# A change to a kernel

A Trainium2 kernel in raw Bass. Each change is traced through the code before it is run; then its result is given, and at the end why.

## The inputs

From the reference program:

~~~python
D_MODEL = 2048
BATCH = 1
SEQ = 256
DEPTH = 1
HEAD_DIM = 128
SB_HEADS = D_MODEL // (2 * HEAD_DIM)
RET_HEADS = D_MODEL // (2 * HEAD_DIM)
SB_WIDTH = SB_HEADS * HEAD_DIM
RET_WIDTH = RET_HEADS * HEAD_DIM
MIX_WIDTH = SB_WIDTH + RET_WIDTH
IN_WIDTH = 4 * SB_WIDTH + 4 * RET_WIDTH
Q_BLOCK = 128
RET_CHUNK = 128
ROPE_BASE = 10000.0
EPS = 1e-6
DEPTH_2 = 2
N_MEM = 256
SC_WIDTH = 1024
SC_KERNEL = 3
SSD_HEADS = 32
SSD_HEAD_DIM = 64
SSD_WIDTH = SSD_HEADS * SSD_HEAD_DIM
SSD_STATE = 128
SSD_GROUPS = 4
SSD_CONV = 4
SSD_CHUNK = 128
SSD_CONV_DIM = SSD_WIDTH + 2 * SSD_GROUPS * SSD_STATE
DT_MIN = 0.001
DT_MAX = 0.1
MLA_HEADS = 16
MLA_Q_RANK = 768
MLA_KV_RANK = 512
MLA_NOPE = 128
MLA_ROPE = 64
MLA_V = 128
MLA_WIDTH = MLA_HEADS * MLA_V
ROPE_THETA = 10000.0
MEM_HEADS = 4
MEM_HEAD_DIM = 128
MEM_WIDTH = MEM_HEADS * MEM_HEAD_DIM
EVEN_SPLITS = (SC_WIDTH, SC_WIDTH, SC_WIDTH, SC_WIDTH,
               SSD_WIDTH, SSD_CONV_DIM, SSD_HEADS, MEM_WIDTH, MEM_WIDTH)
def setup_inputs(seed=0):
    out = dict(first_inputs(seed))
    for name, value in second_inputs(seed + 1).items():
        if name != "x":
            out[name + "_2"] = value
    return out
def setup_inputs(seed=0):
    import zlib
    import numpy as np
    out = dict(_drawn_inputs(seed))
    spreads = {}
    factors = {'norm_gain': 3.391,
     'sb_q_gain': 8.0,
     'sb_k_gain': 8.0,
     'ret_norm_gain': 7.405,
     'mem_norm_w_2': 8.0,
     'ssd_conv_b_2': 7.192,
     'mem_k0_2': 4.096,
     'mem_v0_2': 3.28,
     'norm1_w_2': 6.436,
     'mla_q_norm_w_2': 8.0,
     'mla_kv_norm_w_2': 8.0,
     'mem_k1_2': 3.47,
     'mem_v1_2': 2.791}
    for name, (base, spread) in spreads.items():
        noise = np.random.default_rng([zlib.crc32(name.encode()), seed]).standard_normal(out[name].shape)
        drawn = base * np.exp(spread * noise) if base else spread * noise
        out[name] = __import__('jax').numpy.asarray(drawn.astype(out[name].dtype))
    for name, factor in factors.items():
        out[name] = (out[name] * factor).astype(out[name].dtype)
    return out
~~~

## The kernel

This version passes the check below. Parts that the changes do not touch are left out, as marked.

~~~python
from contextlib import ExitStack
import numpy as np
import concourse.bass as bass
from concourse import mybir
F32 = mybir.dt.float32
F32R = mybir.dt.float32r
I32 = mybir.dt.int32
ALU = mybir.AluOpType
ACT = mybir.ActivationFunctionType
AX = mybir.AxisListType.X
NP = 128
S = 256
KT = 16
HD = 128
D_MODEL = KT * NP
EPS = 1e-6
MASKED = -1.0e30
SLOTS, HIGH_SLOTS = 7, 5
AHEAD = 3
SETS = 2
# ... lines 21 to 34 left out
VEC, NVEC = layout(("c", 16), ("norm_gain", 16), ("b_ada", 48), ("ret_gain", 8), ("sb_q_gain", 1), ("sb_k_gain", 1),
# ... lines 36 to 38 left out
CON, NCON = layout(("ones", 128), ("ident", 128), ("rot64", 128), ("dup", 128), ("rotdup", 128), ("mask", 384),
                   ("inv_freq", 1))
CON1, NCON1 = layout(("neg_tri", 128), ("neg_ones", 128), ("rot128", 128), ("strict", 384), ("rel", 384),
                     ("cos", 256), ("sin", 256), ("log_gamma", 8))
SBQ, SBK, SBV, SBZ, RTQ, RTK, RTV, RTZ = (8 * i for i in range(8))
MEM_RAW, FIRST_CON, FIRST_WORK = 32, 64, 72
# ... lines 45 to 50 stand in the diff
Y3 = [24 + 2 * k for k in range(16)]
SCB, SCC, SCV, SCZ, SSZ, XS, SSB, SSC, MQ, MZ = 0, 8, 16, 24, 32, 48, 64, 68, 72, 76
XDT, DTP, SS_BUF, CUM, CONV_ACC, CONV_E, SCOL = 0, 16, 16, 22, 24, 28, 80
QT, KVT, CT, ZC, KR = 0, 24, 24, 56, 80
ANGLE, C_SQ, C_RS, C_H, ROPE_T = 36, 34, 44, 46, 68
NTILE = 81
# ... lines 57 to 73 stand in the diff
class Link:
    def __init__(self, eng, sem):
        self.eng, self.sem, self.n = eng, sem, 0
    def __call__(self, ins):
        self.n += 1
        ins.then_inc(self.sem, 1)
        self.eng.wait_ge(self.sem, self.n)
def at(start, n):
# ... lines 82 to 87 stand in the diff
    return src
def build(nc, io):
    with ExitStack() as ctx:
# ... lines 91 to 100 left out
        def sem(name):
            return ctx.enter_context(nc.semaphore(name))
        raw = sb("raw", [NP, SLOTS, 1024])
        w_lo = sb("w_lo", [NP, SLOTS, 1024], F32R, place=top[0] - SLOTS * 4096)
        w_hi = sb("w_hi", [NP, HIGH_SLOTS, 1024], F32R)
        xT = sb("xT", [NP, KT, S])
        kv_place = top[0]
        memkv = sb("memkv", [NP, 16, S])
        xA = sb("xA", [NP, KT, 2 * S], F32R)
        p_place = top[0]
        P = sb("P", [NP, NTILE, S])
        W = sb("W", [NP, 2048])
        vec = sb("vec", [NP, NVEC])
        con = sb("con", [NP, NCON])
# ... lines 115 to 117 left out
        col = sb("col", [NP, 24])
        def in_p(tile):
            return p_place + tile * S * 4
        mem_raw = P[:, MEM_RAW:MEM_RAW + KT, :]
        xM = sb("xM", [NP, KT, 2 * S], F32R, place=in_p(0))
# ... lines 123 to 131 left out
        hA, cqH, kvH, yMH = (x[:, :, 0:S] for x in (xA, xQ, xK, yM))
        lA, cqL, kvL, yML = (x[:, :, S:2 * S] for x in (xA, xQ, xK, yM))
        cum_hi = sb("cum_hi", [NP, S], F32R, place=in_p(CUM + 1))
        cum_lo = sb("cum_lo", [NP, S], F32R)
        ident_r = sb("ident_r", [NP, SSD_HEADS], F32R, place=in_p(SCOL) + 200 * 4)
        pos_i = sb("pos_i", [NP, S], I32, place=in_p(ANGLE + 6))
        psG = ctx.enter_context(nc.psum_tensor("psG", [NP, 2 * SETS, 512], F32))
        psH = ctx.enter_context(nc.psum_tensor("psH", [NP, 4, 512], F32))
        def V(name, i=0, n=1):
            return vec[:, at(VEC[name] + i, n)]
        def C(name, n=NP, rows=slice(0, NP)):
            return con[rows, CON[name]:CON[name] + n]
        def C1(name, n=NP):
            return con1[:, CON1[name]:CON1[name] + n]
# ... lines 146 to 151 stand in the diff
        loaded = {n: sem("loaded_" + n) for n in ("x", "vec", "con", "con1", "pos", "late")}
        mem_loaded = [sem(f"mem_loaded{i}") for i in range(4)]
        ada_loaded = [sem(f"ada_loaded{i}") for i in range(len(ADA_RING))]
        ada_used, stored = sem("ada_used"), sem("stored")
        act_step, dve_step = sem("act_step"), sem("dve_step")
        q = {n: sem(n) for n in (
# ... lines 158 to 164 stand in the diff
            "rp_red rp_tab rk_rot rk_done rq_rot rq_done cn_sq cn_ss cn_rs cn_h cn_hi cn_lo "
            "ml_s ml_mx ml_p ml_pn ml_t ml_pt ml_o ml_y zc_done m3_y m3_hi m3_lo f3_y f3_hi f3_lo fin_y"
        ).split()}
        def set_of(g, b):
            return SETS * ((g.b0 + b) % SETS)
# ... lines 170 to 182 left out
        def norm_ready(n):
            return lambda tiles: (q["nm_lo"], 16 * n + tiles)
        def heads_of_kv(col0, heads, kk):
            def src(block, chunk):
                w = io["w_ukv"][kk * NP * chunk:kk * NP * chunk + kk * NP, :].rearrange("(k p) (h n) -> p k h n", p=NP, n=256)
                h0 = heads * block + col0 // 256
                return w[:, :, h0:h0 + heads, col0 % 256:col0 % 256 + NP]
            return src
        h1 = dict(x=from_a, ready=norm_ready(1))
        def early(k0):
            return dict(x=lambda k: xA[:, k0 + k, :], ready=lambda tiles: (q["nm_lo"], 16 + k0 + tiles), adds=k0 > 0, per=8)
# ... lines 194 to 203 stand in the diff
        G_SBV0, G_SBV = (Gemm(8, 2, columns(w_in, 2048, 512, 2, row0=k0 * NP), cols=512, kk=2, tokens=copy_tokens(SBV),
                              **early(k0)) for k0 in (0, 8))
        G_RTV = Gemm(KT, 2, columns(w_in, 6144, 512, 2), cols=512, kk=2, tokens=copy_tokens(RTV), **h1)
        G_SBZ = Gemm(KT, 4, columns(w_in, 3072), dst=into(SBZ), **h1)
# ... lines 208 to 211 left out
        G_DT = Gemm(KT, 1, columns(w_in0, 9216, NP, 8), dst=lambda b: P[0:32, DTP:DTP + 1, :], cols=NP, kk=8, rows=32,
                    bias=vec[0:32, VEC["dt_bias"]:VEC["dt_bias"] + 1], **h2)
# ... lines 214 to 222 left out
        G_OUT0 = Gemm(28, 8, columns(io["w_out0"], 0), from_p(Y2),
                      ready=lambda tiles: (q["f2_lo"], tiles // 4), pair=True)
# ... lines 225 to 230 left out
        G_UQ = Gemm(6, 12, columns(io["w_uq"], 0, kk=3), lambda k: xQ[:, k, :], dst=into(QT), kk=3, pair=True,
                    ready=lambda tiles: (q["cn_lo"], tiles))
        from_k = dict(by_tile=True, x=lambda k: xK[:, k, :], ready=lambda tiles: (q["cn_lo"], 6 + tiles))
        G_UK = [Gemm(4, 2, heads_of_kv(1024 * u, 2, 4), **from_k,
                     dst=lambda b, u=u: P[:, KVT + 8 * u + 4 * b:KVT + 8 * u + 4 * b + 3:2, :]) for u in range(4)]
# ... lines 236 to 240 left out
        G_OUT1 = Gemm(20, 8, columns(io["w_out1"], 0), lambda k: from_p(Y3)(k) if k < KT else yM[:, k - KT, :],
                      ready=lambda tiles: (q["f3_lo"], tiles // 4) if tiles <= KT else (q["m3_lo"], 1), pair=True)
        ORDER = [*G_MEM, G_SBQK0, G_RTQK0, G_SBV0, G_SBQK, G_SBV, G_RTQK, G_RTV, G_SBZ, G_RTZ, G_OUT,
# ... lines 244 to 246 left out
        for i, g in enumerate(ORDER):
            if i:
                before = ORDER[i - 1]
# ... lines 250 to 253 left out
        CHUNKS = [(g, b, c) for g in ORDER for b, c in g.order]
        BLOCKS = [(g, b) for g in ORDER for b in range(g.blocks)]
# ... lines 256 to 258 left out
        PLACE, LOADS = {}, []
        for j, (kind, n) in enumerate(ITEMS):
            by_tile = CHUNKS[n][0].by_tile
            LOADS.append((LOADS[j - SLOTS] if j >= SLOTS else 0) + (CHUNKS[n][0].kk if by_tile else 1))
            PLACE[kind, n] = j
        ADA_SLOT = [m % len(ADA_RING) for m in range(2 * ADA_HALF)] + [m % GATE_RING for m in range(ADA_HALF)]
        ADA_BEFORE = [max([i for i in range(m) if ADA_SLOT[i] == ADA_SLOT[m]], default=None) for m in range(3 * ADA_HALF)]
        ADA_COUNT = [ADA_SLOT[:m + 1].count(ADA_SLOT[m]) for m in range(3 * ADA_HALF)]
        def arrived(eng, kind, n):
            j = PLACE[kind, n]
            eng.wait_ge(raw_loaded[j % SLOTS], 16 * LOADS[j])
        def landed(eng, g, blocks=None):
            eng.wait_ge(scalar_landed if g.by_scalar else vector_landed,
                        g.landed0 + (g.blocks if blocks is None else blocks))
        def products_done(eng, g, block=None):
# ... lines 274 to 284 stand in the diff
                kind, n = ITEMS[j]
                if j >= SLOTS:
                    sp.wait_ge(chunk_used, ITEMS[j - SLOTS][1] + 1)
                _, b, c = CHUNKS[n]
                src, out = g.src(b, c), low(n, raw).rearrange("p (k n) -> p k n", k=g.kk)
                if g.by_tile:
                    for k in range(g.kk):
# ... lines 292 to 297 stand in the diff
        def split_hi(act, n):
            arrived(act, "weight", n)
            if n >= HIGH_SLOTS:
                act.wait_ge(chunk_used, n + 1 - HIGH_SLOTS)
            nc.scalar.activation(high(n), low(n, raw), ACT.Copy).then_inc(hi_ready, 1)
        def split_lo(dve, n):
            dve.wait_ge(hi_ready, n + 1)
            nc.vector.tensor_tensor(low(n), low(n, raw), high(n), ALU.subtract).then_inc(lo_ready, 1)
        def run_split(eng, split, g, hook, hook_first, block_done):
            for i, (b, c) in enumerate(g.order):
# ... lines 308 to 310 left out
                if g.c0 + i + AHEAD < len(CHUNKS):
                    split(eng, g.c0 + i + AHEAD)
# ... lines 313 to 320 stand in the diff
            bank = set_of(g, b)
            return psG[0:g.rows, bank:bank + g.parts, half * S:half * S + S]
        def take_product(act, g, b):
            if g.residual or g.adds:
                return
            products_done(act, g, b)
            if g.tokens:
# ... lines 328 to 344 stand in the diff
                hi, lo = high(n), low(n)
                s, p = g.position(i)
                for kk in range(g.kk):
                    k = g.kk * c + kk
                    first, end = k == 0, k == g.kt - 1
                    x = g.x(k)
                    if g.tokens:
                        w = slice(kk * 512, kk * 512 + 512)
                        for h in range(2):
                            out = psG[:, bank + h, :]
                            x_hi, x_lo = x[:, h * NP:h * NP + NP], x[:, S + h * NP:S + h * NP + NP]
                            nc.tensor.matmul(out, x_hi, hi[:, w], start=first, stop=False)
# ... lines 357 to 366 stand in the diff
                        hook(s, p)
                hook(s, p + 1)
# ... lines 369 to 378 left out
        gate_3_buf = memkv[:, 0:4, :].rearrange("p t s -> p (t s)")
        def gate_buf(g):
            return tiles(SBK + 4 * (g % 2), 4)
# ... lines 382 to 388 stand in the diff
            return W[:, 1024 + t % 4 * S:1024 + t % 4 * S + S]
        def mem_p(n):
            return P[:, SCB:SCB + 2, :] if n < MEM_HEADS else W[:, 512:1024].rearrange("p (b s) -> p b s", b=2)
# ... lines 392 to 401 left out
            return QT + 3 * (n // 2) + n % 2
        block = ctx.enter_context(nc.Block())
# ... lines 404 to 415 stand in the diff
                    sp.wait_ge(q["ada_cols"], 2)
                    sp.dma_start(con1[:, :], io["con1"]).then_inc(loaded["con1"], 16)
            out = io["out"].rearrange("(t p) s -> p t s", p=NP)
            for g in range(4):
                sp.wait_ge(q["fin_y"], 4 * g + 4)
                sp.dma_start(out[:, 4 * g:4 * g + 4, :], P[:, 4 * g:4 * g + 4, :]).then_inc(stored, 16)
# ... lines 422 to 439 stand in the diff
            pool.wait_ge(q["sb_y"], 4)
            pool.wait_ge(loaded["con1"], 16)
            landed(pool, G_RTQK)
# ... lines 443 to 455 left out
            pool.dma_start(C("dup", S), io["con"][:, CON["dup"]:CON["dup"] + S]).then_inc(loaded["late"], 16)
            add_squares(3)
            landed(pool, G_OUT0)
            pool.dma_start(pos_i[:, :], io["pos"]).then_inc(loaded["pos"], 16)
            pool.dma_start(C("mask", 384), io["mask_odd"]).then_inc(loaded["late"], 16)
            add_squares(4)
        @block.scalar
        def _(act):
            f = nc.scalar.activation
            link = Link(act, act_step)
            def exp_ln_tables():
                act.add_instruction(mybir.InstLoadActFuncSet(name=nc.get_next_instruction_name(), ins=[], outs=[],
# ... lines 468 to 474 stand in the diff
                f(norm_squares(n, g).rearrange("p (t s) -> p t s", t=4), src[:, 4 * g:4 * g + 4, :], ACT.Square)\
                 .then_inc(q["nm_sq"], 1)
# ... lines 477 to 485 left out
            def norm_inverse_root(n):
                act.wait_ge(q["nm_ss"], 4 * n + 4)
                f(norm_root_of(n), psH[:, norm_bank(n), 0:S], ACT.Ln, scale=1.0 / D_MODEL, bias=EPS)\
                 .then_inc(q["nm_ln"], 1)
                act.wait_ge(q["nm_ln"], n + 1)
                f(norm_root_of(n), norm_root_of(n), ACT.Exp, scale=-0.5).then_inc(q["nm_rs"], 1)
# ... lines 492 to 498 stand in the diff
                        f(x_hi, norm_h(t), ACT.Identity, bias=shift[:, t:t + 1]).then_inc(q["nm_hi"], 1)
            def gained_hi(n, t, gain):
                f(hA[:, t, :], xT[:, t, :], ACT.Copy, scale=gain[:, t:t + 1]).then_inc(q["nm_hi"], 1)
# ... lines 502 to 522 left out
            def norm_root(dst, src, width, name, value):
                link(f(dst, src, ACT.Ln, scale=1.0 / width, bias=EPS))
                f(dst, dst, ACT.Exp, scale=-0.5).then_inc(q[name], value)
# ... lines 526 to 532 left out
            def first():
                for n in range(AHEAD):
                    split_hi(act, n)
            def run(g, hook=no_hook, hook_first=True, before_taken=lambda: None):
                def block_done(b):
                    before_taken()
                    take_product(act, g, b)
# ... lines 540 to 556 stand in the diff
            def half_norm(half, step):
                norm_hi(1, mod, range(8 * half + 3 * step, 8 * half + min(8, 3 * step + 3)))
            def early_hook(unit):
# ... lines 560 to 573 left out
            def sb_hook(n, p):
# ... lines 575 to 579 left out
                if p == 3:
                    act.wait_ge(q["sb_ssq"], n + 1)
                    f(sb_a.rearrange("p (b s) -> p b s", b=2), psH[:, BB:BC + 1, :], ACT.Ln, scale=1.0 / HD,
                      bias=EPS).then_inc(q["sb_ln"], 1)
                    act.wait_ge(q["sb_ln"], n + 1)
                    f(sb_a, sb_a, ACT.Exp, scale=-0.5).then_inc(q["sb_rs"], 1)
                if p == 9:
                    act.wait_ge(q["sb_az"], n + 1)
                    f(sb_sp, sb_sp, ACT.Exp, scale=-1.0).then_inc(q["sb_e"], 1)
                    act.wait_ge(q["sb_e"], n + 1)
                    f(sb_sp, sb_sp, ACT.Ln, bias=1.0).then_inc(q["sb_l"], 1)
# ... lines 591 to 594 left out
            act.wait_ge(loaded["con1"], 16)
            run(G_RTV, lambda b, p: sb_hook(2 + b, p), before_taken=lambda: act.wait_ge(ada_used, 3 * ADA_HALF))
            def rt_hook(n, p):
                if p == 3:
                    act.wait_ge(q["rt_rot"], n + 1)
                    for h in range(2):
                        f(rt_d[:, h * 384:h * 384 + 384], C1("rel", 384), ACT.Exp,
                          scale=con1[:, CON1["log_gamma"] + 2 * n + h:CON1["log_gamma"] + 2 * n + h + 1]).then_inc(q["rt_D"], 1)
# ... lines 603 to 812 left out
            def hi_3(g):
                act.wait_ge(q["f3_y"], g + 1)
                for u in range(2):
                    t = QT + 3 * (2 * g + u)
                    f(y_parts(Y3, 4 * g + 2 * u, 2)[0], P[:, t:t + 2, :], ACT.Copy).then_inc(q["f3_hi"], 1)
            def zc_hook(b, p):
                mla_hook(4 * b + p // 4, p % 4)
                if b == 0:
# ... lines 821 to 824 left out
                    if p == 12:
                        act.wait_ge(q["m3_y"], 1)
                        f(yMH, P[:, MQ:MQ + 4, :], ACT.Copy).then_inc(q["m3_hi"], 1)
# ... lines 828 to 854 left out
        def _(dve):
            v = nc.vector
            link = Link(dve, dve_step)
            def norm_step(n, src, gain, shift, t, t0, t1):
                lag = 2
                if t < t1:
                    if t >= 4:
                        dve.wait_ge(q["nm_lo"], 16 * n + t - 3)
                    v.scalar_tensor_tensor(out=norm_h(t), in0=src[:, t, :], scalar=gain[:, t:t + 1], in1=norm_root_of(n),
                                           op0=ALU.mult, op1=ALU.mult).then_inc(q["nm_h"], 1)
# ... lines 865 to 880 stand in the diff
                                       op0=ALU.mult, op1=ALU.subtract).then_inc(q["nm_lo"], 1)
            def gained_hook(n, gemm, gain):
# ... lines 883 to 896 left out
            def first():
# ... lines 898 to 903 left out
            def add_product(g, b, gate):
                if g.by_scalar:
                    return
                if g.copied:
# ... lines 908 to 914 stand in the diff
                        ins = v.tensor_tensor(out, out, root, ALU.mult)
                        if g.bias is not None:
# ... lines 917 to 921 left out
                if g.tokens:
                    out, bank = g.tokens(b), set_of(g, b)
                    v.tensor_tensor(out, psG[:, bank:bank + 2, :], out, ALU.add).then_inc(vector_landed, 1)
                    return
                x = g.dst(b) if g.dst else xT[:, 2 * b:2 * b + 2, :]
                for half in range(2):
                    src = product(g, b, half)
# ... lines 929 to 941 left out
            link(v.tensor_scalar(col[:, 0:1], V("sb_q_gain"), float(HD) ** -0.5, None, ALU.mult))
            def ada_add(m):
                half, k, part = ADA_ORDER[m]
                dve.wait_ge(ada_loaded[ADA_SLOT[m]], 16 * ADA_COUNT[m])
                src, out = ada_ring[ADA_SLOT[m]][:, :], ada_sum[:, part, :] if part < 2 else gate_sum[:, :]
                if k == 0 and half:
                    dve.wait_ge(q["ada_cols" if part < 2 else "gate_cols"], 1)
                if k == 0:
                    v.tensor_scalar(out, src, silc[:, k:k + 1], None, ALU.mult).then_inc(ada_used, 1)
                else:
# ... lines 952 to 959 stand in the diff
                    return x.rearrange("p (c t) -> p c t", c=2)[:, :, 8 * half:8 * half + 8]
                link(v.tensor_tensor(cols(mod[:, 0:32]), cols(psH[:, BD, 0:32]), cols(V("b_ada", 0, 32)), ALU.add))
                link(v.scalar_tensor_tensor(out=gs[:, 8 * half:8 * half + 8], in0=mod[:, 16 + 8 * half:24 + 8 * half], scalar=1.0,
                                            in1=V("norm_gain", 8 * half, 8), op0=ALU.add, op1=ALU.mult))
            def half_norm(half, step):
                if step == 0:
                    modulation(half)
                    dve.wait_ge(q["nm_rs"], 2)
                for t in (range(0, 4), range(4, 7), range(7, 10))[step]:
                    norm_step(1, xT, gs, mod, 8 * half + t, 8 * half, 8 * half + 8)
# ... lines 970 to 982 stand in the diff
                            half_norm(half, u - (units - 3))
                return hook
            for i, g in enumerate(G_MEM):
# ... lines 986 to 1002 left out
            dve.wait_ge(loaded["con1"], 16)
# ... lines 1004 to 1006 left out
            def sb_hook(n, p):
# ... lines 1008 to 1011 left out
                    v.scalar_tensor_tensor(out=sb_qk[:, 512:1024], in0=tiles(n * 2 + SBK, 2), scalar=V("sb_k_gain"),
                                           in1=sb_a[:, 512:1024], op0=ALU.mult, op1=ALU.mult).then_inc(q["sb_qk"], 1)
                if p == 8:
                    dve.wait_ge(q["sb_z"], n + 1)
                    v.tensor_tensor(heads(sb_z, 2), psH[:, BB:BC + 1, 0:384], strict2, ALU.add).then_inc(q["sb_zs"], 1)
# ... lines 1017 to 1076 left out
                v.tensor_tensor(y, y, z, ALU.mult).then_inc(q["f1_yz"], 1)
# ... lines 1078 to 1081 left out
                v.tensor_tensor(y, y, gate_buf(g), ALU.mult).then_inc(q["f1_y"], 1)
            def lo_1(g):
                dve.wait_ge(q["f1_hi"], g + 1)
                hi, lo = y_parts(Y1, 4 * g, 4)
                v.tensor_tensor(lo, P[:, GATED1[g][0]:GATED1[g][0] + 4, :], hi, ALU.subtract).then_inc(q["f1_lo"], 1)
# ... lines 1087 to 1113 left out
            def dt_hook(bb, p):
                t, e, da = (P[0:32, DTP + i, :] for i in range(3))
                cum = P[0:32, CUM, :]
                if bb == 0 and p == 1:
                    landed(dve, G_DT)
                    v.scalar_tensor_tensor(out=e, in0=t, scalar=-1.0, in1=t, op0=ALU.mult, op1=ALU.max).then_inc(q["dt_abs"], 1)
                if bb == 0 and p == 6:
                    dve.wait_ge(q["dt_ln"], 1)
# ... lines 1122 to 1126 left out
                    v.tensor_scalar(e[:, 0:NP], cum[:, 0:NP], cum[:, NP - 1:NP], -1.0, ALU.subtract, ALU.mult)\
                     .then_inc(q["dt_cum"], 1)
                if bb == 0 and p == 13:
                    dve.wait_ge(q["cum_hi"], 1)
                    v.tensor_tensor(cum_lo[0:SSD_HEADS, :], P[0:SSD_HEADS, CUM, :], cum_hi[0:SSD_HEADS, :],
# ... lines 1132 to 1138 stand in the diff
                    if tap == 1:
                        dve.wait_ge(q["cv_acc"], n * 4 + 4)
                    else:
                        dve.wait_ge(q["cv_tap"], n * 12 + 4 * (tap - 1))
                    for j in range(4):
                        acc = P[:, CONV_ACC + j, tap:S]
                        src = P[:, n * 4 + XS + j, 0:S - tap]
# ... lines 1146 to 1165 left out
            def ssd_hook(g, p):
                if p == 1:
                    dve.wait_ge(q["ss_G"], g + 1)
                    v.tensor_tensor(ss_g, psH[:, BA, 0:384], C("mask", 384), ALU.mult).then_inc(q["ss_gm"], 1)
# ... lines 1170 to 1427 left out
            dve.wait_ge(q["nm_rs"], 6)
# ... lines 1429 to 1432 left out
        def _(pe):
            mm = nc.tensor.matmul
# ... lines 1435 to 1437 left out
            def sum_squares(n, groups=range(4)):
                for g in groups:
                    added = g < 3
                    if added:
                        pe.wait_ge(q["nm_pre"], 3 * n + g + 1)
                    else:
                        pe.wait_ge(q["nm_sq"], 4 * n + g + 1)
                    for j in range(1 if added else 4):
                        ins = mm(psH[:, norm_bank(n), 0:S], ones, norm_squares(n, g)[:, j * S:j * S + S],
                                 start=g == 0 and j == 0, stop=g == 3 and j == 3)
                    ins.then_inc(q["nm_ss"], 1)
# ... lines 1449 to 1459 left out
            def modulation_columns(half):
                pe.wait_ge(ada_used, ADA_HALF * (half + 1))
                ada_columns(ada_sum[:, 0, :], 8 * half, None)
                ada_columns(ada_sum[:, 1, :], KT + 8 * half, "ada_cols", first=False)
# ... lines 1464 to 1475 stand in the diff
            def early_hook(u0):
                def hook(b, p):
                    if u0 + 8 * b + p // 2 == EARLY_UNITS - 4 and p % 2:
# ... lines 1479 to 1485 left out
            pe.wait_ge(loaded["con1"], 16)
            def sb_hook(n, p):
                if p == 2:
# ... lines 1489 to 1492 left out
                    mm(psH[:, BC, :], ones, sb_a[:, 512:1024], start=True, stop=True).then_inc(q["sb_ssq"], 1)
# ... lines 1494 to 1500 left out
                if p == 12:
                    pe.wait_ge(q["sb_sp"], n + 1)
                    for h, bank in ((0, BA), (1, BD)):
                        sp = sb_sp[:, h * 384:h * 384 + 384]
# ... lines 1505 to 1734 left out
    con = {
        "ones": np.ones((NP, NP)), "ident": np.eye(NP), "rot64": rot64, "dup": np.where(p == n % 64, 1.0, 0.0),
        "rotdup": np.where(p < 64, np.concatenate([rot64[:, 0:64], rot64[:, 0:64]], 1), 0.0),
        "mask": np.concatenate([past, np.ones((NP, NP)), past], 1),
        "inv_freq": np.float32(10000.0) ** (-(p % 32).astype(np.float32) / np.float32(32)),
    }
# ... lines 1741 to 1759 left out
def kernel(**inputs):
# ... lines 1761 to 1763 left out
    def by_feature(x):
        return x.reshape(-1, NP).T
    def taps(x):
        return x.reshape(x.shape[0], -1, NP).transpose(2, 1, 0).reshape(NP, -1)
    def by_head(x):
# ... lines 1769 to 1775 stand in the diff
        by_feature(np.repeat(a["ssd_d_2"], 64)), by_head(a["ssd_dt_bias_2"]), by_head(a["ssd_a_log_2"])], axis=1)
    pairs = a["mla_w_uq_2"].reshape(-1, MLA_HEADS // 2, 2, 192)
# ... lines 1778 to 1780 left out
    con, con1, mask_odd = constants()
# ... lines 1782 to 1790 left out
    given, io = {}, {}
    for name, x in arrays.items():
        x = np.ascontiguousarray(x)
        given["in_" + name] = x
        io[name] = nc.dram_tensor("in_" + name, x.shape, mybir.dt.from_np(x.dtype), kind="ExternalInput").ap()
    io["out"] = nc.dram_tensor("out_0", (KT * NP, S), F32, kind="ExternalOutput").ap()
# ... lines 1797 to 1799 left out
~~~

## The check

Each version is built for the chip and then run in the instruction-level simulator with its race detector on. The run must end, and the outputs must be finite and agree with the reference within bounds. A version can fail by a data race, a semaphore race, a deadlock, NaN or inf, wrong values, a read of memory that it has not written, or a refusal by the build. The simulator fills memory that was never written with NaN and refuses most reads of bytes that still belong to an earlier tile.

## Change 1, to the kernel above

~~~diff
--- before.py
+++ after.py
@@ -45,6 +45,7 @@
 ADA_SUM, ADA_RING, GATE_SUM = 64, (48, 52, 56, 60, 72, 76), 60
 ADA_HALF = 32
 MEM_UNITS, EARLY_UNITS = 32, 40
+MEM_ROOT = 80
 GATE_RING = 3
 Y1 = [16 + 2 * k for k in range(8)] + [2 * k for k in range(4)] + [48 + 2 * k for k in range(4)]
 Y2 = [32 + 2 * k for k in range(12)] + [64 + 2 * k for k in range(4)] + [56 + 2 * k for k in range(4)] + [8 + 2 * k for k in range(8)]
@@ -57,17 +58,18 @@
 BA, BB, BC, BD = range(4)
 class Gemm:
     def __init__(self, kt, blocks, src, x, dst=None, cols=256, kk=4, ready=None, tokens=None, pair=False, rows=NP,
-                 bias=None, by_tile=False, adds=False, per=None, norm=None):
+                 bias=None, by_tile=False, adds=False, per=None, norm=None, wide=False):
         self.kt, self.blocks, self.src, self.x, self.dst, self.cols, self.kk = kt, blocks, src, x, dst, cols, kk
         self.ready, self.tokens, self.rows, self.bias, self.by_tile = ready, tokens, rows, bias, by_tile
         self.residual = dst is None and tokens is None
         self.adds, self.per, self.norm = adds, per or kt // 2, norm
         self.copied, self.by_scalar = not adds and bool(dst), not adds and bool(tokens)
-        self.chunks, self.parts = kt // kk, cols // NP
-        self.order = [(b, c) for b in range(blocks) for c in range(self.chunks)]
+        self.chunks, self.parts, self.wide = kt // kk, cols // NP, wide
+        self.order = [(b, c) for b in range(1 if wide else blocks) for c in range(self.chunks)]
         if pair:
             self.order[0:2 * self.chunks] = [(b, c) for c in range(self.chunks) for b in range(2)]
-        self.last = [self.order.index((b, self.chunks - 1)) for b in range(blocks)]
+        self.last = [self.chunks - 1 if wide else self.order.index((b, self.chunks - 1)) for b in range(blocks)]
+        self.elements = kk * cols * (blocks if wide else 1)
         self.c0 = self.b0 = self.landed0 = self.copied0 = 0
     def position(self, i):
         return i // self.per, 2 * (i % self.per)
@@ -82,6 +84,10 @@
     return slice(start, start + n) if isinstance(start, int) else bass.ds(start, n)
 def rows(w, row, n, col, cols):
     return w[row:row + n * NP, col:col + cols].rearrange("(k p) n -> p k n", p=NP)
+def rows_behind(w, row0):
+    def src(block, chunk):
+        return w[row0:row0 + KT * NP, :].rearrange("(p t) n -> p t n", t=KT)[:, 2 * chunk:2 * chunk + 2, :]
+    return src
 def columns(w, col0, cols=256, kk=4, row0=0):
     def src(block, chunk):
         return rows(w, row0 + kk * NP * chunk, kk, col0 + block * cols, cols)
@@ -146,6 +152,7 @@
         def tiles(t, n=1):
             return P[:, at(t, n), :].rearrange("p t s -> p (t s)")
         ones, ident = C("ones"), C("ident")
+        mem_root_col = col[:, 16:18]
         raw_loaded = [sem(f"raw_loaded{i}") for i in range(SLOTS)]
         hi_ready, lo_ready, chunk_used, copied = sem("hi_ready"), sem("lo_ready"), sem("chunk_used"), sem("copied")
         vector_landed, scalar_landed = sem("vector_landed"), sem("scalar_landed")
@@ -158,7 +165,7 @@
             "gate_log gate_lsig gate_sig silc_e ada_cols gate_cols nm_sq nm_pair nm_pre nm_ss nm_ln nm_rs nm_h nm_hi nm_lo "
             "sb_sq sb_ssq sb_ln sb_rs sb_qk sb_z sb_zs sb_az sb_e sb_l sb_sp sb_S sb_arg sb_w sb_o sb_y "
             "rt_t0 rt_rot rt_s rt_qk rt_D rt_z rt_at rt_o rt_os rt_mu rt_xc rt_sq rt_var rt_ln rt_rs rt_y "
-            "f1_yz f1_y f1_hi f1_lo dt_abs dt_ln dt_cum cum_hi cum_lo dt_T dt_col "
+            "f1_yz f1_y f1_hi f1_lo dt_abs dt_ln dt_cum cum_hi cum_lo dt_T mem_col "
             "cv_acc cv_tap cv_a cv_e cv_l cv_b cv_s cv_done xt xd_done "
             "ss_G ss_gm ss_cb ss_arg ss_exp ss_M ss_y ss_o yb_y yb_sq yb_ss yb_rs yb_done "
             "ma_s ma_mx ma_p ma_pn ma_t ma_pt ma_o ma_y sc_cv sc_tap sc_done f2_y f2_hi f2_lo "
@@ -194,10 +201,10 @@
         w_in, mem_w = io["w_in"], io["mem_w"]
         G_MEM = []
         for i in range(2):
-            at0 = dict(x=lambda k: xM[:, k, :], ready=norm_ready(0))
-            G_MEM += [Gemm(KT, 2, columns(mem_w, 0, row0=2 * i * KT * NP), dst=lambda b, i=i: memkv[:, 8 * i + 2 * b:8 * i + 2 * b + 2, :],
-                           pair=i == 0, **at0),
-                      Gemm(KT, 1, columns(mem_w, 0, 512, 2, row0=(2 * i + 1) * KT * NP), cols=512, kk=2,
+            at0 = dict(x=lambda k: xM[:, k, :], ready=norm_ready(0), kk=2, norm=0)
+            G_MEM += [Gemm(KT, 2, rows_behind(mem_w, 2 * i * KT * NP), dst=lambda b, i=i: memkv[:, 8 * i + 2 * b:8 * i + 2 * b + 2, :],
+                           wide=True, **at0),
+                      Gemm(KT, 1, rows_behind(mem_w, (2 * i + 1) * KT * NP), cols=512,
                            tokens=by_head(memkv[:, 8 * i + 4:8 * i + 8, :]), **at0)]
         G_SBQK0, G_SBQK = (Gemm(8, 8, columns(w_in, 0, row0=k0 * NP), dst=into(SBQ), pair=True, **early(k0)) for k0 in (0, 8))
         G_RTQK0, G_RTQK = (Gemm(8, 8, columns(w_in, 4096, row0=k0 * NP), dst=into(RTQ), **early(k0)) for k0 in (0, 8))
@@ -274,11 +281,11 @@
             eng.wait_ge(chunk_used, g.c0 + (len(g.order) if block is None else g.last[block] + 1))
         def high(n):
             g = CHUNKS[n][0]
-            return w_hi[:, n % HIGH_SLOTS, 0:g.kk * g.cols]
+            return w_hi[:, n % HIGH_SLOTS, 0:g.elements]
         def low(n, t=None):
             g = CHUNKS[n][0]
-            return (w_lo if t is None else t)[:, PLACE["weight", n] % SLOTS, 0:g.kk * g.cols]
-        def load_weights(sp, g):
+            return (w_lo if t is None else t)[:, PLACE["weight", n] % SLOTS, 0:g.elements]
+        def load_weights(sp, g, behind=None):
             j = PLACE["weight", g.c0]
             end = PLACE["weight", g.c0 + len(g.order)] if g is not ORDER[-1] else len(ITEMS)
             for j in range(j, end):
@@ -292,6 +299,8 @@
                         sp.dma_start(out[:, k, :].rearrange("p (h n) -> p h n", n=NP), src[:, k]).then_inc(raw_loaded[j % SLOTS], 16)
                 else:
                     sp.dma_start(out, src).then_inc(raw_loaded[j % SLOTS], 16)
+                if behind:
+                    behind(c)
         def ada_rows(k, part, half):
             c0 = D_MODEL * part + D_MODEL // 2 * half
             return io["w_ada"][NP * k:NP * k + NP, c0:c0 + D_MODEL // 2]
@@ -313,8 +322,9 @@
                 if not hook_first:
                     hook(s, p)
                 hook(s, p + 1)
-                if i == g.last[b]:
-                    block_done(b)
+                for block in range(g.blocks):
+                    if i == g.last[block]:
+                        block_done(block)
         def no_hook(b, p):
             pass
         def product(g, b, half):
@@ -328,17 +338,22 @@
                 out, src = g.tokens(b), psG[:, set_of(g, b):set_of(g, b) + 2, :]
                 if len(out.shape) == 4:
                     src = src.rearrange("p h (t d) -> p h t d", t=4)
+                if g.norm is not None:
+                    nc.scalar.activation(out[:, 0], src[:, 0], ACT.Copy, scale=mem_root_col[:, 0:1])
+                    nc.scalar.activation(out[:, 1], src[:, 1], ACT.Copy, scale=mem_root_col[:, 1:2]).then_inc(scalar_landed, 1)
+                    return
                 nc.scalar.activation(out, src, ACT.Copy).then_inc(scalar_landed, 1)
-            elif g.bias is None or g.norm:
+            elif g.bias is None or g.norm is not None:
                 nc.scalar.activation(g.dst(b), product(g, b, 0), ACT.Copy).then_inc(copied, 1)
             else:
                 nc.scalar.activation(g.dst(b), product(g, b, 0), ACT.Identity, bias=g.bias).then_inc(copied, 1)
         def run_products(pe, g, hook=no_hook):
             for i, (b, c) in enumerate(g.order):
                 n, bank = g.c0 + i, set_of(g, b)
-                if c == 0 and g.b0 + b >= SETS:
-                    before, block = BLOCKS[g.b0 + b - SETS]
-                    landed(pe, before, block + 1)
+                for a in range(2 if g.wide else 1):
+                    if c == 0 and g.b0 + b + a >= SETS:
+                        before, block = BLOCKS[g.b0 + b + a - SETS]
+                        landed(pe, before, block + 1)
                 if g.ready:
                     pe.wait_ge(*g.ready(g.kk * (c + 1)))
                 pe.wait_ge(lo_ready, n + 1)
@@ -357,10 +372,12 @@
                             nc.tensor.matmul(out, x_hi, lo[:, w], start=False, stop=False)
                             last = nc.tensor.matmul(out, x_lo, hi[:, w], start=False, stop=end)
                     else:
-                        for f in range(g.parts):
-                            w = slice(kk * g.cols + f * NP, kk * g.cols + f * NP + NP)
-                            nc.tensor.matmul(psG[:, bank + f, :], hi[:, w], x, start=first, stop=False)
-                            last = nc.tensor.matmul(psG[:, bank + f, S:2 * S], lo[:, w], x[:, 0:S], start=False, stop=end)
+                        width = g.elements // g.kk
+                        for f in range(width // NP):
+                            w = slice(kk * width + f * NP, kk * width + f * NP + NP)
+                            to = set_of(g, b + f // g.parts) + f % g.parts
+                            nc.tensor.matmul(psG[:, to, :], hi[:, w], x, start=first, stop=False)
+                            last = nc.tensor.matmul(psG[:, to, S:2 * S], lo[:, w], x[:, 0:S], start=False, stop=end)
                     if kk == g.kk - 1:
                         last.then_inc(chunk_used, 1)
                     if 2 * kk + 2 == g.kk:
@@ -382,7 +399,7 @@
         def norm_squares(n, g):
             return W[:, (g % 2) * 1024:(g % 2) * 1024 + 1024]
         def norm_root_of(n):
-            return C("dup", S) if n == 2 else W[:, 1536:1536 + S] if n == 3 else W[:, 0:S]
+            return (P[:, MEM_ROOT, :], W[:, 0:S], C("dup", S), W[:, 1536:1536 + S], W[:, 0:S])[n]
         def norm_bank(n):
             return BB if n == 1 else BA
         def norm_h(t):
@@ -404,12 +421,17 @@
         @block.sync
         def _(sp):
             sp.dma_start(vec[:, :], io["vec"]).then_inc(loaded["vec"], 16)
-            for g in range(4):
-                sp.dma_start(mem_raw[:, 4 * g:4 * g + 4, :], io["memT"].rearrange("(t p) s -> p t s", p=NP)[:, 4 * g:4 * g + 4, :])\
+            def load_memory(g):
+                sp.dma_start(mem_raw[:, 4 * g:4 * g + 4, :], io["memT"].rearrange("(p t) s -> p t s", t=KT)[:, 4 * g:4 * g + 4, :])\
                   .then_inc(mem_loaded[g], 16)
-            sp.dma_start(con[:, :], io["con"]).then_inc(loaded["con"], 16)
+            def beside_first(c):
+                if c in (1, 3, 4):
+                    load_memory((1, 3, 4).index(c) + 1)
+                if c == 6:
+                    sp.dma_start(con[:, :], io["con"]).then_inc(loaded["con"], 16)
+            load_memory(0)
             for g in ORDER:
-                load_weights(sp, g)
+                load_weights(sp, g, beside_first if g is G_MEM[0] else None)
                 if g is G_MEM[0]:
                     sp.dma_start(xT[:, :, :], io["xT"].rearrange("(t p) s -> p t s", p=NP)).then_inc(loaded["x"], 16)
                 if g is G_SBQK:
@@ -422,18 +444,20 @@
             sp.wait_ge(stored, 64)
         @block.gpsimd
         def _(pool):
-            def add_squares(n):
-                for g in range(3):
+            def add_squares(n, groups=range(3)):
+                for g in groups:
                     a = norm_squares(n, g)
                     pool.wait_ge(q["nm_sq"], 4 * n + g + 1)
                     nc.gpsimd.tensor_tensor(a[:, 0:512], a[:, 0:512], a[:, 512:1024], ALU.add).then_inc(q["nm_pair"], 1)
                     pool.wait_ge(q["nm_pair"], 3 * n + g + 1)
                     nc.gpsimd.tensor_tensor(a[:, 0:S], a[:, 0:S], a[:, S:512], ALU.add).then_inc(q["nm_pre"], 1)
-            add_squares(0)
+            pool.wait_ge(mem_loaded[1], 16)
             for m, (half, k, part) in enumerate(ADA_ORDER):
                 slot = ADA_SLOT[m]
-                if m == 20:
-                    add_squares(1)
+                if m in (6, 7, 9):
+                    add_squares(0, [(6, 7, 9).index(m)])
+                if m in (17, 19, 22):
+                    add_squares(1, [(17, 19, 22).index(m)])
                 if ADA_BEFORE[m] is not None:
                     pool.wait_ge(ada_used, ADA_BEFORE[m] + 1)
                 pool.dma_start(ada_ring[slot][:, :], ada_rows(k, part, half)).then_inc(ada_loaded[slot], 16)
@@ -468,7 +492,7 @@
                                                              act_func_set_id=EXP_LN_TABLES))
             exp_ln_tables()
             def norm_square(n, g, src):
-                if n and g == 0:
+                if n > 1 and g == 0:
                     act.wait_ge(q["nm_lo"], 16 * n)
                 if g >= 2:
                     act.wait_ge(q["nm_ss"], 4 * n + g - 1)
@@ -492,7 +516,7 @@
             def norm_hi(n, shift=None, tiles=range(KT)):
                 for t in tiles:
                     act.wait_ge(q["nm_h"], 16 * n + t + 1)
-                    x_hi = (hA if n else xM)[:, t, 0:S]
+                    x_hi = hA[:, t, 0:S]
                     if shift is None:
                         f(x_hi, norm_h(t), ACT.Copy).then_inc(q["nm_hi"], 1)
                     else:
@@ -540,17 +564,29 @@
                 run_split(act, split_hi, g, hook, hook_first, block_done)
             act.wait_ge(loaded["vec"], 16)
             f(silc[:, :], V("c", 0, 16), ACT.Exp, scale=-1.0).then_inc(q["silc_e"], 1)
-            for g in range(4):
+            def mem_hi(g):
                 act.wait_ge(mem_loaded[g], 16)
-                norm_square(0, g, mem_raw)
+                for t in range(4 * g, 4 * g + 4):
+                    f(xM[:, t, 0:S], mem_raw[:, t, :], ACT.Copy, scale=V("mem_norm", t)).then_inc(q["nm_hi"], 1)
+            def mem_root():
+                norm_inverse_root(0)
+                act.wait_ge(q["mem_col"], 1)
+                f(mem_root_col, psH[:, BC, 0:2], ACT.Copy).then_inc(q["mem_col"], 1)
+                act.wait_ge(q["mem_col"], 2)
+            mem_hi(0)
             first()
-            norm_inverse_root(0)
-            norm_hi(0)
             def mem_hook_1(unit):
-                if unit in (6, 8, 11, 13):
+                if unit in (0, 2, 4):
+                    mem_hi(unit // 2 + 1)
+                if unit in (0, 1, 3, 5):
+                    norm_square(0, (0, 1, 3, 5).index(unit), mem_raw)
+                if unit == 7:
+                    mem_root()
+                if unit == 8:
                     act.wait_ge(loaded["x"], 16)
-                    norm_square(1, (6, 8, 11, 13).index(unit), xT)
-                if unit == 18:
+                if unit in (8, 10, 12, 14):
+                    norm_square(1, (8, 10, 12, 14).index(unit), xT)
+                if unit == 19:
                     norm_inverse_root(1)
                 if unit >= MEM_UNITS - 3:
                     half_norm(0, unit - (MEM_UNITS - 3))
@@ -865,16 +901,12 @@
                 if t >= t0 + lag:
                     u = t - lag
                     dve.wait_ge(q["nm_hi"], 16 * n + u + 1)
-                    x = (xA if n else xM)[:, u, :]
+                    x = xA[:, u, :]
                     if shift is None:
                         v.tensor_tensor(x[:, S:2 * S], norm_h(u), x[:, 0:S], ALU.subtract).then_inc(q["nm_lo"], 1)
                     else:
                         v.scalar_tensor_tensor(out=x[:, S:2 * S], in0=norm_h(u), scalar=shift[:, u:u + 1],
                                                in1=x[:, 0:S], op0=ALU.add, op1=ALU.subtract).then_inc(q["nm_lo"], 1)
-            def norm(n, src, gain):
-                dve.wait_ge(q["nm_rs"], n + 1)
-                for t in range(KT + 2):
-                    norm_step(n, src, gain, None, t, 0, KT)
             def gained_lo(n, t, gain):
                 dve.wait_ge(q["nm_hi"], 16 * n + t + 1)
                 v.scalar_tensor_tensor(out=lA[:, t, :], in0=xT[:, t, :], scalar=gain[:, t:t + 1], in1=hA[:, t, :],
@@ -908,7 +940,7 @@
                     dve.wait_ge(copied, g.copied0 + b + 1)
                     out = g.dst(b)
                     ins = v.tensor_tensor(out, product(g, b, 1), out, ALU.add)
-                    if g.norm:
+                    if g.norm is not None:
                         link(ins)
                         dve.wait_ge(*((q["nm_rs"], 5) if g in G_ZC else (q["nm_rs"], g.norm + 1)))
                         root = (moved_root if g in G_ZC else norm_root_of(g.norm))[0:g.rows].unsqueeze(1).broadcast_to([g.rows, g.parts, S])
@@ -952,8 +984,13 @@
                     dve.wait_ge(ada_used, m - (m < 2 * ADA_HALF))
                     v.scalar_tensor_tensor(out=out, in0=src, scalar=silc[:, k:k + 1], in1=out, op0=ALU.mult,
                                            op1=ALU.add).then_inc(ada_used, 1)
+            def mem_lo(g):
+                for t in range(4 * g, 4 * g + 4):
+                    dve.wait_ge(q["nm_hi"], t + 1)
+                    v.scalar_tensor_tensor(out=xM[:, t, S:2 * S], in0=mem_raw[:, t, :], scalar=V("mem_norm", t),
+                                           in1=xM[:, t, 0:S], op0=ALU.mult, op1=ALU.subtract).then_inc(q["nm_lo"], 1)
+            mem_lo(0)
             first()
-            norm(0, mem_raw, V("mem_norm", 0, 16))
             def modulation(half):
                 dve.wait_ge(q["ada_cols"], half + 1)
                 def cols(x):
@@ -970,13 +1007,18 @@
             def ada_units(units):
                 done = [0]
                 for u in range(units):
-                    done.append(done[-1] + (u < units - 4) + (units == MEM_UNITS and u < 4) - (units == EARLY_UNITS and u % 9 == 8))
+                    if units == MEM_UNITS:
+                        done.append(done[-1] + (4 <= u < units - 3) + (4 <= u < units - 3 and u % 4 == 0))
+                    else:
+                        done.append(done[-1] + (u < units - 4) - (u % 9 == 8))
                 return done
             def ada_hook(u0, units, half):
                 done = ada_units(units)
                 def hook(b, p):
                     if p % 2 == 0:
                         u = u0 + 8 * b + p // 2
+                        if units == MEM_UNITS and u in (0, 2, 4):
+                            mem_lo(u // 2 + 1)
                         for m in range(done[u], done[u + 1]):
                             ada_add(ADA_HALF * half + m)
                         if u >= units - 3:
@@ -1132,7 +1174,7 @@
                                     ALU.subtract).then_inc(q["cum_lo"], 1)
                 if bb == 0 and p == 11:
                     dve.wait_ge(q["dt_T"], 1)
-                    v.tensor_copy(P[:, SCOL, 0:160], psH[:, BA, 0:160]).then_inc(q["dt_col"], 1)
+                    v.tensor_copy(P[:, SCOL, 0:160], psH[:, BA, 0:160])
             def conv_hook(n, p):
                 if p in (1, 3, 5):
                     tap = (p + 1) // 2
@@ -1464,12 +1506,22 @@
             def gate_columns(half):
                 pe.wait_ge(ada_used, 2 * ADA_HALF + KT * (half + 1))
                 ada_columns(gate_sum[:, :], 32 + 8 * half, "gate_cols")
-            pe.wait_ge(loaded["con"], 16)
-            sum_squares(0)
             def mem_tail_hook(i, p):
-                if (i, p) in ((1, 5), (1, 9), (1, 15), (2, 3)):
-                    sum_squares(1, [((1, 5), (1, 9), (1, 15), (2, 3)).index((i, p))])
-                if 8 * i + p // 2 == MEM_UNITS - 4 and p % 2:
+                u = 8 * i + p // 2
+                if p % 2 == 0:
+                    return
+                if u == 3:
+                    pe.wait_ge(loaded["con"], 16)
+                if u in (3, 4, 5, 6):
+                    sum_squares(0, [u - 3])
+                if u == 7:
+                    pe.wait_ge(q["nm_rs"], 1)
+                    for h in range(2):
+                        ins = mm(psH[:, BC, h:h + 1], norm_root_of(0)[:, h * NP:h * NP + NP], ident[:, 0:1], start=h == 0, stop=h == 1)
+                    ins.then_inc(q["mem_col"], 1)
+                if u in (10, 12, 14, 16):
+                    sum_squares(1, [(10, 12, 14, 16).index(u)])
+                if u == MEM_UNITS - 4:
                     modulation_columns(0)
             for i, g in enumerate(G_MEM):
                 run_products(pe, g, lambda b, p: mem_tail_hook(i, p))
@@ -1769,7 +1821,7 @@
         return np.pad(x.reshape(-1, 1), ((0, NP - x.size), (0, 0)))
     vec = np.concatenate([
         by_feature(a["c"]), by_feature(a["norm_gain"]), by_feature(a["b_ada"]), by_feature(a["ret_norm_gain"]),
-        by_feature(a["sb_q_gain"]), by_feature(a["sb_k_gain"]), by_feature(a["mem_norm_w_2"]),
+        by_feature(a["sb_q_gain"]), by_feature(a["sb_k_gain"]), a["mem_norm_w_2"].reshape(NP, -1),
         by_feature(a["norm0_w_2"]), by_feature(a["norm1_w_2"]), by_feature(a["final_norm_w_2"]),
         by_feature(a["mla_q_norm_w_2"]), by_feature(a["mla_kv_norm_w_2"]), taps(a["sc_conv_w_2"]),
         taps(a["ssd_conv_w_2"]), by_feature(a["ssd_conv_b_2"]), by_feature(a["ssd_norm_w_2"]),
~~~

### Trace

1. The hunks, in order.
 - `MEM_ROOT = 80`: a P tile for the memory norm's root.
 - `Gemm`: gains `wide` and `elements`. `order` and `last` collapse to one block loop when wide.
 - `rows_behind`: weight rows are read as `(p t) n`.
 - `mem_root_col = col[:, 16:18]`.
 - Semaphore `dt_col` is replaced by `mem_col`.
 - `G_MEM`: now kk=2, norm=0, with the first of each pair wide.
 - `high`, `low`, `load_weights`: use `elements`, with a `behind` callback.
 - `run_split`: calls `block_done` for every block whose last chunk is i.
 - `take_product`: scales by the root column; `g.norm is not None`.
 - `run_products`: waits for two sets when wide and spans all psG banks.
 - `norm_root_of`: becomes a tuple.
 - Sync queue: memory loads are interleaved with weights.
 - Pool: `add_squares` is split and moved to m in 6, 7, 9 and 17, 19, 22.
 - ACT: `norm_square` waits for `nm_lo` only for n > 1; `norm_hi` writes hA only; `mem_hi` and `mem_root` replace the n=0 norm.
 - DVE: `norm` is removed, `mem_lo` added, `ada_units` rescheduled.
 - `dt_col` increment dropped.
 - PE: new hook units.
 - Host: `mem_norm_w_2` reshaped.

2. Feature order. `memT`, the weights and the gain all use feature = 16p + t: "(p t) s", "(p t) n" with t = 2·chunk + kk, and `reshape(NP, -1)`. The product sums over the same pairs, so the permutation is consistent.

3. Wide shapes. `elements` = 2·256·2 = 1024, which fits a slot of 1024. width = 512, so f runs 0..3. `to` is set_of(g,0)+0, +1, then set_of(g,1)+0, +1: four distinct banks of psG. At c = 0 the loop over a waits for both sets. `last` is 7 for both blocks, and `products_done` waits for c0 + 8. Closed.

4. Does the sync queue stall? Chunks 0..6 have j < 7 and need no wait. Memory groups 1, 2, 3 go out behind c = 1, 3, 4, and con behind c = 6. Chunk 7 is the first with `chunk_used` to wait for. Chunk 0 needs nm_lo ≥ 2, given by `mem_lo(0)` after group 0. No cycle here.

5. Does the early part run through units 0..7? Chunk 2 needs nm_lo ≥ 6 from `mem_lo(1)` at unit 0. Chunk 4 needs 10, from unit 2; chunk 6 needs 14, from unit 4. ACT unit 3 waits nm_ss ≥ 1: PE at u = 3 needs nm_pre ≥ 1, and Pool reaches m = 6 without an earlier `ada_used` wait. Pool m = 7 follows `ada_used` ≥ 1, from DVE unit 4, which runs `ada_add(0)` and `ada_add(1)`. m = 9 follows `ada_used` ≥ 3, from DVE unit 5. PE u = 6 gives nm_ss = 4, so ACT unit 7 computes the root and nm_rs = 1. This part drains.

6. `mem_col`. PE writes psH bank BC columns 0 and 1, the first with start, so column 1's bit is clear and it overwrites; the Trainium skill's PSUM page says a matmul without `first_mm` overwrites where the bit is clear. PE increments to 1, ACT waits for 1, copies, increments to 2 and waits for 2. ACT's own increment cannot satisfy its first wait. out[m] = root[0, m], the token's value. Closed.

7. `ada_units`: u from 4 to 28 is 25 adds, plus one extra at 4, 8, 12, 16, 20, 24, 28, total 32 = `ADA_HALF`. Agrees.

8. W reuse after the dropped wait. `norm_square(1, 0, xT)` at unit 8 overwrites W[0:1024], last read for n=0 by PE in group 2. ACT already waited nm_ss ≥ 4 in `norm_inverse_root(0)` at unit 7. Ordered. The n=0 root sits in P tile 80, beyond mem_raw (32..47), the ring (ends at 79) and xM (0..31). The hidden uses of `col` cannot be checked for columns 16, 17.

9. Removing `norm(0, mem_raw, ...)` removes its increments; each counter is recounted. It ran `norm_step` for t = 0..17, and each t < 16 executed `v.scalar_tensor_tensor(out=norm_h(t), ...).then_inc(q["nm_h"], 1)`: 16 increments of `nm_h`. It also gave 16 of `nm_lo`, while `norm_hi(0)` gave 16 of `nm_hi`. The replacements are `mem_hi`, with `.then_inc(q["nm_hi"], 1)` over 4·4 = 16 tiles, and `mem_lo`, with `.then_inc(q["nm_lo"], 1)` over 16. So nm_hi and nm_lo keep their base of 16. Who now supplies the base of 16 for `nm_h`?

10. `mem_hi`, `mem_lo`, `mem_root` and the PE and Pool hunks contain no `nm_h`. The only printed increment is the one in `norm_step`, now first called for n = 1. The waiter is unchanged: in `norm_hi`, `act.wait_ge(q["nm_h"], 16 * n + t + 1)`. For n = 1, t = 0 this is 17.

11. Run the meeting by hand. At unit 29 (MEM_UNITS − 3) ACT calls `half_norm(0, 0)`, which calls `norm_hi(1, mod, range(0, 3))` and waits nm_h ≥ 17. DVE calls its own `half_norm(0, 0)`: `modulation(0)`, nm_rs ≥ 2, then `norm_step(1, ...)` for t = 0..3. At t = 0 nm_h becomes 1, at t = 1 it becomes 2, and at t = 2 it becomes 3. There t ≥ t0 + lag, so DVE does `dve.wait_ge(q["nm_hi"], 16 * n + u + 1)` with u = 0, that is 17. nm_hi is 16, and its 17th increment is the ACT instruction behind the nm_h wait. ACT needs nm_h = 17 and sees 3; DVE needs nm_hi = 17 and sees 16. Neither moves.

12. Could a different schedule release it? Even if DVE ran every n = 1 step, all 16 tiles would leave nm_h at 16, one short of 17. In the earlier kernel the 16 from n = 0 made these same lines work. Gained norms do not help: the printed `gained_hi` and `gained_lo` use nm_hi and nm_lo, and come later. The stop does not depend on timing.

13. Remaining places. The token copy's first half has no increment, but the second half's increment follows it on ACT, whose queue the Trainium skill calls strict FIFO. The `nm_rs` wait in `add_product` is norm + 1 = 1, met at unit 7. `dt_col` has no printed reader, and a hidden one would stop at the missing name.

14. Weighing: steps 2 to 8 close. Steps 9 to 12 show a certain stall of ACT and DVE at memory unit 29, with PE and the loads then starving behind them. It is met on every schedule, before any output is stored. The forecast is a deadlock.

Verdict before the run: it deadlocks (chance of passing: 3 in 100).

### Result

The version deadlocked.

~~~text
DeadlockException: Deadlock detected!
simulate(): machine quiescent with 12 timeline(s) still parked — deadlock:
  Core 0: PE waits for PL, PL waits for DVE, DVE waits for ACT, ACT waits for PE.
  Core 0: PE is stuck at I-7691 (Matmult, kernel.py:1488): nm_pre (Sem141) is 5 and must be >= 6. PL I-1312 (TensorTensor, kernel.py:453) would add 1, but comes 2 instructions after I-1308, where PL is stuck; 9 more instructions would add to it.
  Core 0: PL is stuck at I-1308 (DMACopy, kernel.py:463): ada_used (Sem129) is 15 and must be >= 16. DVE I-4351 (TensorScalarPtr, kernel.py:985) would add 1, but comes 2 instructions after I-4348, where DVE is stuck; 80 more instructions would add to it.
  Core 0: DVE is stuck at I-4348 (TensorTensor, kernel.py:314): hi_ready (Sem107) is 19 and must be >= 20. ACT I-1634 (Activation, kernel.py:311) would add 1, but comes 3 instructions after I-1630, where ACT is stuck; 540 more instructions would add to it.
  Core 0: ACT is stuck at I-1630 (Activation, kernel.py:342): chunk_used (Sem109) is 15 and must be >= 16. PE I-7705 (Matmult, kernel.py:373) would add 1, but comes 13 instructions after I-7691, where PE is stuck; 544 more instructions would ad
~~~

## Trying a fix

The message shows a four-engine ring. PE, behind chunk 14 (`chunk_used` 15), needs `nm_pre` 6 for `sum_squares(1, [2])`. Pool gives it at `m == 22`, but is held at the copy for m = 21, which needs `ada_used` 16. By `ada_units`, DVE has 15 after unit 15; the 16th comes in unit 16, behind `split_lo` of chunk 19. ACT owes `hi_ready` 20 but stands in `take_product`, needing `chunk_used` 16 from PE. The 22 in `(17, 19, 22)` set it off. Adding at m = 21, before that copy's wait, needs only `ada_used` 15. The message, cut at its end, is not the trace's stall; steps 9 to 11 hold as well, so the `nm_h` wait in `norm_hi` must lose the removed base of 16.

~~~diff
--- before.py
+++ after.py
@@ -457,6 +457,6 @@
                 if m in (6, 7, 9):
                     add_squares(0, [(6, 7, 9).index(m)])
-                if m in (17, 19, 22):
-                    add_squares(1, [(17, 19, 22).index(m)])
+                if m in (17, 19, 21):
+                    add_squares(1, [(17, 19, 21).index(m)])
                 if ADA_BEFORE[m] is not None:
                     pool.wait_ge(ada_used, ADA_BEFORE[m] + 1)
@@ -516,5 +516,5 @@
             def norm_hi(n, shift=None, tiles=range(KT)):
                 for t in tiles:
-                    act.wait_ge(q["nm_h"], 16 * n + t + 1)
+                    act.wait_ge(q["nm_h"], 16 * (n - 1) + t + 1)
                     x_hi = hA[:, t, 0:S]
                     if shift is None:
~~~

Pool had already issued m = 20, and `nm_sq` 7 comes from ACT's unit 12, so `nm_pre` 6 arrives and PE goes on to chunk 15. At unit 29 `norm_hi` then waits for 1 to 16, exactly the increments of `norm_step(1, ...)`. The risk lies in left-out lines: columns 16 and 17 of `col`, another user of `nm_h`, or a later race that the deadlock hid. Passing is likelier than not. Chance of passing: 77 in 100.

The patched version passed the check.

The run confirms the patched version as a whole; it was not run on a chip. The patch cures the ring. Neither hunk was tested alone, so the `nm_h` hunk rests on the printed count. The try puts the waits for 1 to 16 at unit 29, which is not right: there `norm_hi` waits for 1 to 3, in units 30 and 31 for 4 to 8, and for 9 to 16 only in the `half_norm` calls of the second half. Given up: the copy for m = 21 now also follows `nm_sq` ≥ 7 and group 2's additions. PE's u = 14 still depends on DVE's unit 15; m = 20 would need only `ada_used` ≥ 14.

## Why change 1 failed

The rule is the code's in-order waits: work placed behind a ring-gated DMA inherits that DMA's wait. Before the change all of `add_squares(1)` stood at m = 20, behind `ada_used` ≥ 14, which the schedule then reached at unit 9. For `nm_h`, a wait's base has to equal the increments that remain. A chip would hang as well: the hang page of the Trainium skill names unsatisfiable semaphore waits as a cause.

The trace in hindsight. Right outcome, wrong cause for this stop. Step 1 listed the Pool move to 17, 19, 22, but no step traced it against the ring; step 5 did so only for 6, 7, 9.

Step 14: "It is met on every schedule" is false here: PE stopped after chunk 14, at u = 14, so unit 29 was not reached. Also false there: "PE and the loads then starving behind them"; PE was itself part of the ring.

The `nm_h` count of steps 9 to 12 holds on recount of the printed lines: 16 increments against a first wait for 17. It is a second fault, which the first run did not reach. The deadlock alone does not settle the `col` columns of step 8, but the patched version keeps `col[:, 16:18]` unchanged and passed, so the check found no fault in them.

To carry over. When work in a DMA queue gated by a ring is moved, or the ring's consumer is rescheduled, compute the consumer count that the DMAs before the work wait for, and check that the consumer reaches it without any step that the engine awaiting the work takes only after that wait.
